# A change to a kernel

A Trainium2 kernel in raw Bass. Each change is traced through the code before it is run; then its result is given, and at the end why.

## The inputs

From the reference program:

~~~python
D_MODEL = 1024
BATCH = 1
SEQ = 2048
DEPTH = 1
D_MIX = D_MODEL
D_LRU = D_MIX // 2
D_HY = D_MIX - D_LRU
LRU_HEADS = 8
LRU_HEAD_DIM = D_LRU // LRU_HEADS
LRU_CONV = 4
LRU_C = 8.0
HY_ORDER = 2
HY_CONV = 3
HY_BANDS = 16
HY_EMB = 2 * HY_BANDS + 1
HY_FFN = 64
HY_FAST_DECAY_PCT = 0.3
HY_SLOW_DECAY_PCT = 1.5
HY_DECAY_TARGET = 1e-2
D_IN = 2 * D_LRU + (HY_ORDER + 1) * D_HY
N_GROUPS = 4
EXPERTS_PER_GROUP = 8
N_EXPERTS = N_GROUPS * EXPERTS_PER_GROUP
TOP_K = 2
D_EXPERT = D_MODEL // 2
MOE_BLOCK = 128
EPS = 1e-6
kernel_name = "hybrid_lru_hyena_hmoe_encoder"
~~~

The reference program's inputs, by name, type and shape:

~~~text
x: float32 [1, 2048, 1024]
norm_mix_g: float32 [1, 1024]
w_in: float32 [1, 1024, 2560]
lru_conv_w: float32 [1, 4, 512]
lru_conv_b: float32 [1, 512]
lru_wr_f: float32 [1, 8, 64, 64]
lru_br_f: float32 [1, 512]
lru_wi_f: float32 [1, 8, 64, 64]
lru_bi_f: float32 [1, 512]
lru_lambda_f: float32 [1, 512]
lru_wr_b: float32 [1, 8, 64, 64]
lru_br_b: float32 [1, 512]
lru_wi_b: float32 [1, 8, 64, 64]
lru_bi_b: float32 [1, 512]
lru_lambda_b: float32 [1, 512]
hy_conv_w: float32 [1, 3, 1536]
hy_conv_b: float32 [1, 1536]
hy_filt_w1: float32 [1, 33, 64]
hy_filt_b1: float32 [1, 64]
hy_filt_freq1: float32 [1, 64]
hy_filt_w2: float32 [1, 64, 64]
hy_filt_b2: float32 [1, 64]
hy_filt_freq2: float32 [1, 64]
hy_filt_w3: float32 [1, 64, 2048]
hy_skip: float32 [1, 2, 512]
grp_norm_lru_g: float32 [1, 512]
grp_norm_hy_g: float32 [1, 512]
w_out: float32 [1, 1024, 1024]
norm_ffn_g: float32 [1, 1024]
router_group_w: float32 [1, 1024, 4]
router_group_b: float32 [1, 4]
router_expert_w: float32 [1, 1024, 32]
router_expert_b: float32 [1, 32]
exp_w1: float32 [1, 32, 1024, 512]
exp_w3: float32 [1, 32, 1024, 512]
exp_w2: float32 [1, 32, 512, 1024]
norm_final_g: float32 [1024]
~~~

## The kernel

This version passes the check below. Parts that the changes do not touch are left out, as marked.

~~~python
import math
from contextlib import ExitStack
import numpy as np
import concourse.bass as bass
from concourse import mybir
from concourse.bass import ds
P = 128
SEQ, D = 2048, 1024
CH = 512
KC = D // P
CT = CH // P
NCHUNK = SEQ // 512
EPS = 1e-6
N = 2 * SEQ
R = 64
N1, N2 = P, N // P
HALF = N1 // 2
PAIRS = N2 // 2
# ... lines 19 to 22 left out
N_BLOCKS = SEQ * 2 // P + N_EXP
# ... lines 24 to 31 left out
    def __init__(self, eng, sem, base=0):
        self.eng, self.sem, self.base, self.n = eng, sem, base, 0
# ... lines 34 to 67 left out
            p.send(block)
    for p in reversed(phases):
        next(p, None)
def in_place(nc, ctx, name, shape):
# ... lines 72 to 78 stand in the diff
    C2 = float(np.float32(np.round((2 * math.pi - C1) * 2 ** 21) / 2 ** 21))
    C3 = 2 * math.pi - C1 - C2
# ... lines 81 to 96 stand in the diff
        ka, acc, kt0 = [kst[:, 3], split(ka1)], split(acc_flat), split(gain)
        skip = [dec[R * o:R * o + 1, 0, o, :] for o in range(2)]
        pair = lambda name: ctx.enter_context(nc.psum_tensor(name, [P, 2, CH], F32))
        pk, pa = [pair("fk0"), pair("fk1")], [pair("fp0"), pair("fp1")]
        flat = [pk[n // 2][:, n % 2, :] for n in range(4)]
        junk = pa[1].rearrange("p a n -> p (a n)")
        feats_in, vec_in, w2_in, gain_in, ident_in, f_in = (sem(n, 0) for n in ("feats_in", "vec_in", "w2_in", "gain_in", "ident_in", "f_in"))
        x_in, dec_in, kst_out = [sem(f"x_in{g}", 0) for g in range(GROUPS)], [sem(f"dec_in{s}", 0) for s in range(4)], [sem(f"kst_out{s}", 0) for s in range(3)]
# ... lines 105 to 113 stand in the diff
        tile = lambda j: kt[:, j % 4] if j else kt0
        x_t = dram["x"].rearrange("o (i p) d -> p (o i) d", p=P)
        block = sem.begin()
        @block.sync
        def _(sp):
# ... lines 119 to 121 left out
            for q, name in enumerate(("hy_filt_b1", "hy_filt_freq1", "hy_filt_b2", "hy_filt_freq2")):
# ... lines 123 to 128 left out
            sp.dma_start(ident[:, :], dram["ident"]).then_inc(ident_in, 16)
# ... lines 130 to 133 left out
            def store(i):
                sp.wait_ge(kst_ready, i + 1)
                sp.dma_start(dram["KA"][:, :, order[i], :].rearrange("o p c -> p o c"), kst[:, i % 3]).then_inc(kst_out[i % 3], 16)
            for j in range(N2):
                if j >= 4:
                    sp.wait_ge(k_ready, j - 3)
                sp.dma_start(dec[:, j % 4], dram["decay"][:, j]).then_inc(dec_in[j % 4], 16)
                if j >= 5:
                    store(j - 5)
# ... lines 143 to 150 stand in the diff
        def _(pool):
            pool.memset(w2[:, :], 0.0).then_inc(w2_zero, 1)
            pool.wait_ge(w2_zero, 1)
            pool.memset(ones[:, :], 1.0).then_inc(summed, 1)
# ... lines 155 to 161 stand in the diff
        def _(pe):
            pe.wait_ge(feats_in, 48)
            for n in range(4):
                pe.matmul(flat[n], w1[:, :], feats[:, n * CH:(n + 1) * CH], start=True, stop=True).then_inc(mlp_mm, 1)
            pe.wait_ge(w2_in, 32)
            pe.wait_ge(mlp_sin, 1)
            for n in range(4):
                pe.matmul(flat[n], w2[:, :], z1[:, n * CH:(n + 1) * CH], start=True, stop=True).then_inc(mlp_mm, 1)
            pe.wait_ge(ident_in, 16)
            pe.wait_ge(squares, NT)
            for i in range(NT):
# ... lines 173 to 175 left out
                for k in range(KC):
                    last = pe.transpose(pa[i % 2][:, k // 4, k % 4 * P:(k % 4 + 1) * P], X[:, i, k * P:(k + 1) * P], ident[:, :])
# ... lines 178 to 180 left out
            view = zz.rearrange("p (q l) -> p l q", l=N2)
            def generate(j):
                if j >= 2:
                    pe.wait_ge(k_ready, j - 1)
                for o in range(2):
                    for h in range(2):
                        rows, out = slice(R * h, R * h + R), slice(R * (h ^ o), R * (h ^ o) + R)
                        last = pe.matmul(pk[j % 2][out, o, :], view[rows, j], w3[rows, o, :], start=True, stop=True)
                last.then_inc(kgen, 1)
            def transform(i):
                j = order[i]
                if j:
                    pe.wait_ge(k_ready, j + 1)
                else:
                    pe.wait_ge(k0_ready, 2)
                if i >= 2:
                    pe.wait_ge(kst_ready, i - 1)
# ... lines 198 to 201 left out
                last.then_inc(fa_done, 1)
            generate(0)
            generate(1)
            for j in range(2, N2):
                generate(j)
                transform(j - 2)
            transform(N2 - 2)
# ... lines 209 to 220 stand in the diff
            for g in range(GROUPS):
                act.dma_start(X[:, g * per:(g + 1) * per, :], x_t[:, g * per:(g + 1) * per, :]).then_inc(x_in[g], 16)
            def square(first, last):
                for i in range(first, last):
# ... lines 225 to 228 left out
                    act.activation(junk, X[:, i, :], ACT.Square, accum_out=ssq[:, i:i + 1]).then_inc(squares, 1)
# ... lines 230 to 233 left out
            def turned(first, last):
                for i in range(first, last):
                    act.wait_ge(tp_ready, i + 1)
                    act.activation(X[:, i, :], pa[i % 2].rearrange("p a n -> p (a n)"), ACT.Copy).then_inc(evacuated, 1)
# ... lines 238 to 246 left out
            act.activation(zz[0:R, :], arg[0:R, :], ACT.Sin).then_inc(mlp_sin, 1)
            act.activation(zz[R:P, 1:SEQ][:, ::-1], arg[R:P, 1:SEQ], ACT.Sin).then_inc(mlp_sin, 1)
            turned(FIRST, NT)
            def magnitude(j):
# ... lines 251 to 267 stand in the diff
                    act.activation(h_hi[:, i, :], X[:, i, :], ACT.Copy).then_inc(high, 1)
            evacuate(N2 - 2)
            evacuate(N2 - 1)
        @block.vector
        def _(dve):
# ... lines 273 to 278 left out
            def reduce_range(layer):
                b, f = 2 * layer, 2 * layer + 1
                for n in range(4):
                    dve.wait_ge(mlp_mm, 4 * layer + n + 1)
                    last = dve.tensor_scalar(arg[:, n * CH:(n + 1) * CH], flat[n], vec[:, b:b + 1], vec[:, f:f + 1], ALU.add, ALU.mult)
                step(last)
                step(dve.tensor_scalar(rnd, arg, 1.0 / (2 * math.pi), MAGIC, ALU.mult, ALU.add))
                step(dve.tensor_scalar(rnd, rnd, MAGIC, None, ALU.subtract))
                for i, part in enumerate((C1, C2, C3)):
# ... lines 288 to 291 left out
            def normalise(first, last):
                for i in range(first, last):
                    dve.wait_ge(rstd_ready, i // (NT // 2) + 1)
                    dve.scalar_tensor_tensor(out=X[:, i, :], in0=X[:, i, :], scalar=rstd[:, i:i + 1], in1=gain[:, :],
                                             op0=ALU.mult, op1=ALU.mult).then_inc(xn_ready, 1)
            def low_part(i):
                dve.wait_ge(high, i + 1)
                dve.tensor_tensor(h_lo[:, i, :], X[:, i, :], h_hi[:, i, :].bitcast(F32), ALU.subtract).then_inc(low, 1)
            dve.memset(zz[R:P, 0:1], 0.0)
# ... lines 301 to 304 left out
            dve.wait_ge(mlp_sin, 1)
            reduce_range(1)
            normalise(FIRST, NT)
            for j in range(N2):
# ... lines 309 to 325 stand in the diff
            dve.wait_ge(skip_in, 32)
# ... lines 327 to 338 stand in the diff
            dve.reciprocal(invn[:, :, :], invn[:, :, :])
Q_CONV_W, Q_CONV_B, Q_BR, Q_BI, Q_LAM = 0, 4, (5, 7), (6, 8), (9, 10)
Q_HW, Q_HB, Q_GA, N_Q = 11, 20, 23, 25
Q_EXP = (25, 26)
def project_and_lru(nc, dram, h_hi, h_lo, invn, ident, ps, marks):
# ... lines 344 to 351 stand in the diff
        tst = sb("tst", [P, NT, P])
        spread_out, xraw, fs = sb("spread0", [P, 2, 4, 2, P]), sb("xraw", [P, 2 + SEQ + 1]), sb("fs0", [P, P])
        xc, T = hc[:, 0, :], [hraw[:, 0, 0:SEQ], hraw[:, 1, 0:SEQ]]
        I, Q = [spread_out.rearrange("p b l g n -> p (b l g n)"), hc[:, 1, :]], tst.rearrange("p t n -> p (t n)")
        G = I[0]
# ... lines 357 to 372 left out
        after = lambda f, n=3: 4 * f + n + 1
# ... lines 374 to 376 left out
        w_in, w_high, w_low = [sem(f"w_in{s}", 0) for s in range(2)], sem("w_high", 0), sem("w_low", 0)
# ... lines 378 to 384 left out
        w_v = dram["w_in"].rearrange("o (k p) n -> p (o k) n", p=P)
        def at_least(eng, s, count):
            if count > 0:
                eng.wait_ge(s, count)
        marks.update(xraw=xraw, WG=WG, fs=fs, mm_done=mm_done, evac=evac, tr_evac=tr_evac, xc_ready=xc_ready, sa_out=sa_out,
                     gates_done=after(gate_place[CT - 1] + 3), projected=after(place["g", CT - 1]))
        block = yield sem
        @block.sync
        def _(sp):
            def load_w(j):
                name, c = TILES[j]
                sp.dma_start(w_raw[:, j % 2], w_v[:, :, COLUMN[name] + c * P:COLUMN[name] + c * P + P]).then_inc(w_in[j % 2], 16)
            def load_gates(c):
                for g, name in enumerate(gates):
                    for h in range(2):
                        src = dram[name].rearrange("o h i j -> (o h) i j")[c * 2 + h]
                        sp.dma_start(WG[R * h:R * h + R, g, R * h:R * h + R], src).then_inc(wg_in, 16)
# ... lines 402 to 409 stand in the diff
            sp.wait_ge(zeroed, 1)
            for name, q in rows:
                a = dram[name]
                v = a.rearrange("o j (r p) -> (o j r) p", p=P) if len(a.shape) == 3 else a.rearrange("o (r p) -> (o r) p", p=P)
# ... lines 414 to 416 left out
            for j, t in enumerate(TILES):
# ... lines 418 to 420 left out
                if j + 2 < len(TILES):
                    load_w(j + 2)
# ... lines 423 to 441 left out
        def _(pe):
            def project(j):
                f, s = place[TILES[j]], j % 2
                pe.wait_ge(w_low, j + 1)
                for n in range(NCHUNK):
                    at_least(pe, evac, after(f - 1, n))
                    out = pj[n].rearrange("p (t q) -> p t q", q=P)
                    for k in range(KC):
                        cols = slice(k * P, k * P + P)
                        hi, lo = h_hi[:, 4 * n:4 * n + 4, cols], h_lo[:, 4 * n:4 * n + 4, cols]
                        for i, (w, h) in enumerate(((w_hi, hi), (w_hi, lo), (w_lo, hi))):
                            last = pe.matmul(out, w[:, s, k, :], h, start=(k == 0 and i == 0), stop=(k == KC - 1 and i == 2))
                    last.then_inc(mm_done, 1)
                    if j == 0 and n == 0:
                        pe.wait_ge(par_in, 16 * 12)
                        pe.transpose(tp[0][:, 0:P], prow[:, :], ident[:, :]).then_inc(pt_t, 1)
# ... lines 458 to 465 left out
            def transposes(s):
                pe.wait_ge(hc_ready, s + 1)
                v = hc[:, s % 2, :].rearrange("p (q l) -> p l q", l=NT)
                for b in range(4):
                    at_least(pe, tr_evac, group(s) + b - 3)
                    for q in range(4):
                        last = pe.transpose(tp[b][:, q * P:(q + 1) * P], v[:, 4 * b + q], ident[:, :])
# ... lines 473 to 498 left out
                    for g in range(4):
                        gate(GATED[TILES[j]], g)
        @block.scalar
# ... lines 502 to 508 stand in the diff
                    act.wait_ge(mm_done, after(f, n))
                    if bias is None:
                        ins = act.activation(out[:, 512 * n:512 * (n + 1)], pj[n], func)
                    else:
                        ins = act.activation(out[:, 512 * n:512 * (n + 1)], pj[n], func, bias=bias)
                    ins.then_inc(evac, 1)
            def evacuate_tile(j, out, func=ACT.Copy):
# ... lines 516 to 520 left out
            def evacuate_turned(s):
                if s % 3 == 1:
                    act.wait_ge(tr_done, s // 3 * PER_C + SPREAD + 8)
                else:
                    at_least(act, tst_out, 16 * (s // 3 * 2 + (s % 3) // 2))
                for b in range(4):
                    act.wait_ge(tr_done, group(s) + b + 1)
                    act.activation(tst[:, 4 * b:4 * b + 4, :], tp[b].rearrange("p (t n) -> p t n", n=P), ACT.Copy).then_inc(tr_evac, 1)
            def evacuate_spread(c):
                first = c * PER_C + SPREAD
                for b in range(4):
                    at_least(act, sa_out[b % 2], 32 * c + 16 * (b // 2))
                    for g in range(2):
                        act.wait_ge(tr_done, first + 2 * b + g + 1)
                        act.activation(spread_out[:, b % 2, :, g, :], tp[2 * b % 4 + g].rearrange("p (t n) -> p t n", n=P), ACT.Copy).then_inc(tr_evac, 1)
# ... lines 536 to 563 left out
            for j in range(12):
                if j == 11:
                    evacuate_tile(j, xraw[:, 2:2 + SEQ])
                else:
                    if j >= 2:
                        act.wait_ge(hc_ready, j - 1)
                    evacuate_tile(j, hraw[:, j % 2, 1:1 + SEQ])
# ... lines 571 to 574 left out
            evacuate_tile(12, hraw[:, 1, 1:1 + SEQ])
# ... lines 576 to 582 left out
            for c in range(CT):
# ... lines 584 to 587 left out
                if c + 1 < CT:
                    j = TILES.index(("x", c + 1))
                    f, out = place[TILES[j]], xraw[:, 2:2 + SEQ]
# ... lines 591 to 601 left out
        def _(dve):
            step = Steps(dve, steps)
            col = lambda q, c: PT[:, q, c:c + 1]
            dve.memset(xraw[:, 0:2], 0.0)
            dve.memset(xraw[:, 2 + SEQ:], 0.0)
            dve.memset(hraw[:, :, 0:1], 0.0)
            dve.memset(hraw[:, :, 1 + SEQ:], 0.0).then_inc(cleared, 1)
            def low(j):
                dve.wait_ge(w_high, j + 1)
                dve.tensor_tensor(w_lo[:, j % 2], w_raw[:, j % 2], w_hi[:, j % 2].bitcast(F32), ALU.subtract).then_inc(w_low, 1)
            by_parity = lambda a: a.rearrange("p (m g) -> p g m", g=2)
            def conv(out, raw, taps, q_w, stride, q_b, c, done, order=lambda a: a):
                step(dve.tensor_scalar(out, order(raw[:, 0:SEQ]), col(q_w, c), col(q_b, c), ALU.mult, ALU.add))
                for j in range(1, taps):
                    ins = dve.scalar_tensor_tensor(out=out, in0=order(raw[:, j:j + SEQ]), scalar=col(q_w + j * stride, c), in1=out,
                                                   op0=ALU.mult, op1=ALU.add)
                    if j < taps - 1:
# ... lines 619 to 669 left out
            step(dve.tensor_tensor(taps, taps, invn[:, :, :].unsqueeze(1).broadcast_to([P, 3, 2, CT]), ALU.mult))
            step(dve.tensor_tensor(PT[:, Q_HB + 1:Q_HB + 3, :], PT[:, Q_HB + 1:Q_HB + 3, :], invn[:, :, :], ALU.mult))
# ... lines 672 to 696 left out
def conv(nc, dram, h_at, ps, marks):
    with ExitStack() as ctx:
        sb = lambda name, shape, dt=F32: ctx.enter_context(nc.sbuf_tensor(name, shape, dt))
        sem = PhaseSemaphores(nc, ctx)
        K = 1024
        at = lambda name, shape, offset, dt=F32: nc.alloc_sbuf_tensor_at(name, shape, dt, offset=offset)
        fwd, inv = at("fwd_b", [P, N2, P], h_at), at("inv_b", [P, PAIRS, 2, P], h_at + 16 * K)
        arena, kin12 = at("arena", [P, 24 * CH], h_at + 32 * K), at("kin12", [P, 2, 2, CH], h_at + 80 * K)
        gate, z = at("gate", [P, NT, CH], h_at + 88 * K), at("z", [P, 4, CH], h_at + 120 * K)
        w_hi, w_lo = at("wo_hi", [P, KC, D], marks["w_at"], F32R), at("wo_lo", [P, KC, D], marks["w_at"] + 32 * K, F32R)
        w_raw = at("wo_raw", [P, KC, D], marks["w_at"] + 32 * K)
        marks["wo"] = w_hi, w_lo
        first, xraw, fs = marks["WG"], marks["xraw"], marks["fs"]
        ia = first[:, 2, 0:HALF]
        pairs = lambda first, n: arena[:, first * CH:(first + 2 * n) * CH].rearrange("p (s r n) -> p s r n", r=2, n=CH)
        zin12, qo, by_r, by_i, zs = pairs(0, 2), pairs(4, 2), pairs(12, 2), pairs(16, 2), pairs(20, 2)
        yr, yi = pairs(8, 1)[:, 0], pairs(10, 1)[:, 0]
        kin, zin = ([xraw[:, k * 2 * CH:(k + 1) * 2 * CH].rearrange("p (r n) -> p r n", n=CH), v[:, 0], v[:, 1]] for k, v in enumerate((kin12, zin12)))
        stage, spread_out = (arena[:, first * CH:(first + 12) * CH].rearrange("p (s a n) -> p s a n", s=3, n=CH) for first in (0, 12))
        pk, pz, pq = [ps[2], ps[0]], ps[3], ps[1]
# ... lines 717 to 724 left out
        i_mm, gated, w_high, w_low = (sem(n, 0) for n in ("i_mm", "gated", "wo_high", "wo_low"))
# ... lines 726 to 742 left out
        def _(sp):
# ... lines 744 to 752 left out
            def load_wo(b):
                sp.dma_start(w_raw[:, 2 * b:2 * b + 2, :], dram["w_out"].rearrange("o (k p) n -> p (o k) n", p=P)[:, 2 * b:2 * b + 2, :]).then_inc(wo_in[b], 16)
# ... lines 755 to 804 left out
        def _(pe):
            def k_product(n):
# ... lines 807 to 814 left out
                for r in range(2):
                    for t in range(2):
                        h = slice(t * HALF, t * HALF + HALF)
                        last = pe.matmul(pk[n % 2][h, r, :], forward(p, t, r), kin[n % 3][:, t, :], start=True, stop=True)
# ... lines 819 to 873 left out
            for l in range(NT + LAG):
                if l < NT:
                    collect(pq[:, l % 2, :], l)
                if l >= LAG:
                    spread((pz, *pk)[(l - LAG) % 3], l - LAG)
# ... lines 879 to 882 left out
        def _(act):
            def signal(n):
                for r in range(2):
# ... lines 886 to 888 left out
                    act.activation(zs[:, n % 2, r, :], pz[:, r, :], ACT.Copy).then_inc(zs_ready, 1)
            def result(n):
# ... lines 891 to 893 left out
                act.activation(qo[:, n % 2], pq[:, :, :], ACT.Copy).then_inc(q_evac, 1)
            def high(k):
                if k % 2 == 0:
                    act.wait_ge(wo_in[k // 2], 16)
                act.activation(w_hi[:, k, :], w_raw[:, k, :], ACT.Copy, scale=gAB[:, k // 4, k % 4:k % 4 + 1]).then_inc(w_high, 1)
# ... lines 899 to 908 left out
            for l in range(NT):
# ... lines 910 to 913 left out
                act.activation(spread_out[:, c % 3, l % 2 * 2, :], (pz, *pk)[l % 3][:, 0, :], ACT.Copy).then_inc(a_act, 1)
            blocks(1)
        @block.gpsimd
        def _(pool):
            for n in range(2 * PAIRS):
# ... lines 919 to 921 left out
                dif = pool.tensor_tensor(yr[:, n % 2, :], by_r[:, n % 2, 0, :], by_i[:, n % 2, 1, :], ALU.subtract)
# ... lines 923 to 928 left out
        def _(dve):
            def products(n):
                dve.wait_ge(k_mm, n + 1)
                for r, out in ((0, by_r), (1, by_i)):
# ... lines 933 to 936 left out
                    dve.tensor_tensor(out[:, n % 2], pk[n % 2][:, :, :], zs[:, n % 2, r, :].unsqueeze(1).broadcast_to([P, 2, CH]), ALU.mult).then_inc(prod, 1)
# ... lines 938 to 946 left out
            def low(k):
                dve.wait_ge(w_high, k + 1)
                dve.scalar_tensor_tensor(out=w_lo[:, k, :], in0=w_raw[:, k, :], scalar=gAB[:, k // 4, k % 4:k % 4 + 1], in1=w_hi[:, k, :].bitcast(F32),
                                         op0=ALU.mult, op1=ALU.subtract).then_inc(w_low, 1)
# ... lines 951 to 965 left out
            for l in range(NT + LAG):
                if l < NT:
                    apply_gate(pq[:, l % 2, :], l)
                if l >= LAG:
# ... lines 970 to 974 left out
                    dve.tensor_copy(spread_out[:, c % 3, t % 2 * 2 + 1, :], (pz, *pk)[t % 3][:, 1, :]).then_inc(a_dve, 1)
# ... lines 976 to 979 left out
            low(KC - 1)
        yield
def transform_tables():
    n = np.arange
    m, n2 = n(N1), n(N2)
# ... lines 985 to 987 left out
    B, Inv = np.zeros((HALF, 2, N2, 2, N2)), np.zeros((HALF, 2, N2, 2, N2))
    for j in range(1, HALF):
# ... lines 990 to 992 left out
        th = 2 * np.pi * np.outer(n2, j + N1 * n(N2)) / N
# ... lines 994 to 997 left out
    for s in range(1, N2):
        part, k = (0, N1 * s) if s < N2 // 2 else (1, HALF + N1 * (s - N2 // 2))
# ... lines 1000 to 1003 left out
    fwd = B.reshape(N2, 2, 2 * N2, 2, N2)
    full = np.zeros((N2, 2, 2 * N2, 2, 2, N2))
    inv = np.zeros((PAIRS, 2, 2, N2, 2, 2, 2 * N2))
    for jj in range(2):
        full[:, jj, :, :, jj] = fwd[:, jj]
        inv[:, :, jj, :, :, jj] = Inv.reshape(PAIRS, 2, 2, 2, N2, 2 * N2)[:, :, jj].transpose(0, 1, 3, 2, 4)
    f = np.float32
    pos, t = n(SEQ, dtype=f), np.linspace(0, 1, SEQ, dtype=f)
    bands = np.linspace(1e-4, 15, 16, dtype=f)
    ang = (f(2 * math.pi / SEQ) * pos)[:, None] * bands
    feats = np.concatenate([t[:, None], np.cos(ang), np.sin(ang)], -1).T
    deltas = np.abs(np.linspace(math.log(1e-2) / 1.5, math.log(1e-2) / 0.3, CH, dtype=f))
    back = np.concatenate([np.zeros(1, f), t[1:][::-1]])
    decay = np.exp(-np.concatenate([t, back])[:, None] * deltas).reshape(N1, N2, CH)
    out = dict(fa_filter=np.stack([F, np.roll(F, HALF, 0)], 1), fa_signal=np.concatenate([F[:HALF], F[:HALF]]), inv_a=IA,
               fwd_b=full.reshape(N2, P, P).transpose(1, 0, 2), inv_b=inv.reshape(PAIRS, P, 2, P).transpose(1, 0, 2, 3),
               feats=feats, decay=np.stack([decay, np.roll(decay, HALF, 0)], 2), ident=np.eye(P))
    return {k: np.ascontiguousarray(v, dtype=f) for k, v in out.items()}
def output_projection(nc, dram, LG, w_hi, w_lo, ident, tables):
    NL = N_GROUPS + N_EXP
    with ExitStack() as ctx:
        sb = lambda name, shape, dt=F32: ctx.enter_context(nc.sbuf_tensor(name, shape, dt))
        sem = PhaseSemaphores(nc, ctx)
        ia = sb("ia5", [P, HALF])
        stage, gate, z = sb("stage5", [P, 3, 4, CH]), sb("gate5", [P, 2, 4, CH]), sb("z5", [P, 2, CH])
        X2 = sb("X2", [P, 4, D])
        rw = sb("rw", [P, KC, NL])
        rb = sb("rb", [P, NL])
        gain = sb("gain_ffn", [P, D])
        ones = sb("ones5", [P, 2])
        yt = sb("yt", [P, 4, CH])
# ... lines 1035 to 1060 left out
        def at_least(eng, s, count):
            if count > 0:
                eng.wait_ge(s, count)
# ... lines 1064 to 1109 left out
        def _(pool):
            pool.memset(ones[:, :], 1.0).then_inc(ones_ready, 1)
# ... lines 1112 to 1118 left out
        def _(pe):
# ... lines 1120 to 1156 left out
            for t in range(NT):
# ... lines 1158 to 1160 left out
                pe.matmul(psq, sq[:, t % 2, 0:P], ones[:, :], start=True, stop=True).then_inc(ssq_mm, 1)
# ... lines 1162 to 1181 left out
        def _(act):
            def first_half(t):
# ... lines 1184 to 1188 left out
                act.activation(y_hi[:, s, 0, :], yt[:, t % 4, :], ACT.Copy).then_inc(ya_round, 1)
            def second_half(t):
# ... lines 1191 to 1195 left out
                act.activation(junk[:, 0:CH], z[:, s, :], ACT.Square, accum_out=st[:, s, 8:9]).then_inc(z_squared, 1)
                act.wait_ge(z_turned, t + 1)
                act.activation(y_hi[:, s, 1, :], pz[:, :], ACT.Copy).then_inc(zb_round, 1)
            def turned(t):
                for b in range(2):
                    act.wait_ge(tr, 2 * t + b + 1)
                    at_least(act, lg_mm, t)
                    act.activation(hT[:, 4 * b:4 * b + 4, :], by_k(pt[b]), ACT.Copy).then_inc(hT_ready, 1)
# ... lines 1204 to 1228 left out
        def _(dve):
# ... lines 1230 to 1239 left out
            def split_a(t):
# ... lines 1241 to 1243 left out
                dve.tensor_tensor(y_lo[:, s, 0, :], yt[:, t % 4, :], y_hi[:, s, 0, :].bitcast(F32), ALU.subtract).then_inc(ya_split, 1)
            def split_b(t):
                s = t % 2
                dve.wait_ge(zb_round, t + 1)
                dve.tensor_tensor(y_lo[:, s, 1, :], pz[:, :], y_hi[:, s, 1, :].bitcast(F32), ALU.subtract).then_inc(zb_split, 1)
# ... lines 1249 to 1251 left out
            for t in range(NT):
# ... lines 1253 to 1257 left out
                dve.tensor_scalar(st[:, s, 0:1], psq[:, 0:1], 1.0 / CH, EPS, ALU.mult, ALU.add).then_inc(ms, 1)
# ... lines 1259 to 1295 left out
def route(nc, LG, weight, idx, spot, nblk, tables, marks):
    NL = N_GROUPS + N_EXP
    FAR = 99.0
    with ExitStack() as ctx:
        sem = PhaseSemaphores(nc, ctx)
        cursor = dict(wy=marks["wy_at"], xg=marks["xg_at"])
        def put(where, name, shape, dt=F32):
            offset = -(-cursor[where] // 32) * 32
            cursor[where] = offset + math.prod(shape[1:]) * (2 if dt == F16 else 4)
            return nc.alloc_sbuf_tensor_at(name, shape, dt, offset=offset)
        tri, ones, pos8, thr, tok, line, again, pad = (tables[n] for n in ("tri", "ones", "pos8", "thr", "tok", "line", "again", "pad"))
# ... lines 1307 to 1309 left out
        sb = lambda name, shape, dt=F32: put("xg", name, shape, dt)
# ... lines 1311 to 1325 left out
        assert cursor["wy"] <= marks["wy_end"] and cursor["xg"] <= marks["xg_end"]
# ... lines 1327 to 1331 left out
        marks.update(idx_set=idx_set, weight_mm=weight_mm, weight_set=weight_set)
        block = yield sem
        @block.tensor
        def _(pe):
# ... lines 1336 to 1338 left out
            pe.matmul(pt[:, :], ones[:, :], rhs, start=True, stop=True).then_inc(counted, 1)
# ... lines 1340 to 1353 left out
        def _(act):
# ... lines 1355 to 1358 left out
            for c in range(2):
                act.wait_ge(hit, BASE + 2 * c + 2)
                act.activation(row[:, c, :, :], row16[:, c, :, :], ACT.Copy).then_inc(row_ready, 1)
        @block.vector
        def _(dve):
# ... lines 1364 to 1366 left out
            def first_max(x, m, c, onehot, n):
                place = pos8[:, 0:n].unsqueeze(1).broadcast_to([P, NT, n])
                step(dve.tensor_reduce(m[:, :], x, AX.X, ALU.max))
                tt(c, x, over_last(m[:, :], n), ALU.is_equal)
                tt(c, c, place, ALU.mult)
                step(dve.tensor_reduce(one1[:, :], c, AX.X, ALU.min))
# ... lines 1373 to 1376 left out
            dve.tensor_tensor(e4[:, :, :], lg, over_last(m4[:, :], 4), ALU.subtract).then_inc(e_ready, 1)
            tt(t32[:, :, :, :], le, over_last(o4[:, :, :], PER_GROUP), ALU.mult)
            step(dve.tensor_reduce(sel[:, :, :], t32.rearrange("p t g e -> p t e g"), AX.X, ALU.add))
# ... lines 1380 to 1382 left out
            dve.tensor_tensor(ex[:, :], m2[:, :], m1[:, :], ALU.subtract).then_inc(e_ready, 1)
            for i, o in enumerate((o1, o2)):
# ... lines 1385 to 1388 left out
            step(dve.tensor_reduce(gp[:, :], e4[:, :, :], AX.X, ALU.add))
# ... lines 1390 to 1399 left out
            step(dve.tensor_reduce(nb[:, :], over[:, :, :], AX.X, ALU.add))
# ... lines 1401 to 1405 left out
            tt(cum[:, :], cum[:, :], nb[:, :], ALU.subtract)
# ... lines 1407 to 1409 left out
            for i in range(2):
                tt(flat[i], flat[i], pos[:, :, :], ALU.mult)
                step(dve.tensor_reduce(sl[:, i, :], flat[i], AX.X, ALU.add))
# ... lines 1413 to 1423 left out
            step(dve.tensor_tensor(g_lo[:, :, :], gates[:, :, :], g_hi[:, :, :].bitcast(F32), ALU.subtract))
            def weigh(c):
                for part, g in enumerate((g_hi, g_lo)):
# ... lines 1427 to 1429 left out
            step(dve.tensor_scalar(idx[:, :], pr[:, 0:IDX_COLS], 1.0, 1.0, ALU.max, ALU.subtract))
# ... lines 1431 to 1439 left out
def experts(nc, dram, nblk, idx, spot, weight, ident, marks):
    with ExitStack() as ctx:
        sb = lambda name, shape, dt=F32: ctx.enter_context(nc.sbuf_tensor(name, shape, dt))
        sem = PhaseSemaphores(nc, ctx)
        FT = D_EXP // P
        SLABS = KC + FT
        PAIRS, H_PAIRS = SLABS // 2, KC // 2
        marks["raw_at"] = -(-nc.sbuf_base // 32) * 32
        raw = sb("w_raw", [P, SLABS, D])
        marks["wh_at"] = -(-nc.sbuf_base // 32) * 32
        wh = [sb("wh_hi", [P, KC, D], F32R), sb("wh_lo", [P, KC, D], F32R)]
        marks["wy_at"] = nc.sbuf_base
        wy = [sb("wy_hi", [P, 2 * FT, D], F32R), sb("wy_lo", [P, 2 * FT, D], F32R)]
        marks["wy_end"] = nc.sbuf_base
        cur, cur_spot = sb("curidx", [P, 1], I32), sb("curspot", [P, 1], I32)
        marks["xg_at"] = nc.sbuf_base
        xg = sb("xg", [P, D])
        x_hi, x_lo = sb("x_hi", [P, KC, P], F32R), sb("x_lo", [P, KC, P], F32R)
# ... lines 1458 to 1460 left out
        marks["xg_end"] = nc.sbuf_base
        bank = lambda name: ctx.enter_context(nc.psum_tensor(name, [P, 512], F32))
        p1, p3, pta = bank("p1"), bank("p3"), bank("pta")
        px, py = [bank("px0"), bank("px1")], [bank("pyy0"), bank("pyy1")]
# ... lines 1465 to 1469 left out
        rounded, lowered, used = sem("w_rnd"), sem("w_low"), sem("w_used")
# ... lines 1471 to 1495 left out
        def _(sp):
            with sp.Fori(0, N_EXP) as e:
                for j in range(SLABS):
                    sp.wait_ge(lowered, BASE + (e - 1) * PAIRS + j // 2 + 1)
                    parts = [("exp_w1", 0, j), ("exp_w3", 1, j)] if j < KC else [("exp_w2", 0, j - KC)]
# ... lines 1501 to 1542 left out
        def _(pe):
# ... lines 1544 to 1546 left out
            def products(acc, hi, lo, k, whi, wlo, n):
                for i, (x, w) in enumerate(((hi, whi), (hi, wlo), (lo, whi))):
                    mm = pe.matmul(acc[:, :], x[:, k, :], w, start=(k == 0 and i == 0), stop=(k == n - 1 and i == 2))
                return mm
            def transpose_x(B):
                pe.wait_ge(xg_in, B * 16 + 16)
                for h in range(2):
                    pe.wait_ge(xlo_ready, BASE + B * 2 + h - 1)
                    for k in range(4 * h, 4 * h + 4):
                        last = pe.transpose(px[h][:, (k % 4) * P:(k % 4 + 1) * P], xg[:, k * P:(k + 1) * P], ident[:, :])
                    last.then_inc(trx, 1)
            def transpose_a():
                for k in range(FT):
                    last = pe.transpose(pta[:, k * P:(k + 1) * P], a[:, k * P:(k + 1) * P], ident[:, :])
# ... lines 1561 to 1575 left out
            def body(e, B):
                pe.wait_ge(a_ready, BASE + B + 1)
                for k in range(KC):
# ... lines 1579 to 1582 left out
                    for acc, cols in ((p1, slice(0, D_EXP)), (p3, slice(D_EXP, 2 * D_EXP))):
                        mm = products(acc, x_hi, x_lo, k, wh[0][:, k, cols], wh[1][:, k, cols], KC)
# ... lines 1585 to 1594 left out
        def _(act):
            def split_x(B):
                for h in range(2):
                    act.wait_ge(trx, BASE + B * 2 + h + 1)
                    act.activation(x_hi[:, 4 * h:4 * h + 4, :], px[h].rearrange("p (k n) -> p k n", k=4), ACT.Copy).then_inc(xhi_ready, 1)
            def split_a(B):
                act.wait_ge(tra, BASE + B + 1)
                act.activation(a_hi[:, :, :], pta.rearrange("p (k n) -> p k n", k=FT), ACT.Copy).then_inc(ahi_ready, 1)
            def store_y(B):
                act.wait_ge(y_done, BASE + B + 1)
                act.wait_ge(y_added, BASE + B)
                for c in range(2):
                    copy = act.activation(yb[:, c * 512:(c + 1) * 512], py[c][:, :], ACT.Copy, scale=weight[:, ds(B, 1)])
                copy.then_inc(y_evac, 1)
            def split_w(e, B, r, some=range(PAIRS)):
                for pair in some:
                    j = 2 * pair
                    for slab in (j, j + 1):
                        act.wait_ge(raw_in[slab], BASE + (e + 1) * (32 if slab < KC else 16))
                    if pair < H_PAIRS:
                        act.wait_ge(used, BASE + B * KC + j + 2 - KC)
                        place = wh[0][:, j:j + 2, :]
                    else:
                        act.wait_ge(y_done, BASE + B + 1)
                        place = wy[0][:, r * FT + j - KC:r * FT + j - KC + 2, :]
                    act.activation(place, raw[:, j:j + 2, :], ACT.Copy).then_inc(rounded, 1)
# ... lines 1621 to 1625 left out
            def body(e, B):
                split_a(B)
                store_y(B)
                act.wait_ge(used, BASE + B * KC + KC)
# ... lines 1630 to 1638 left out
        def _(dve):
            def split_x(B):
                for h in range(2):
                    dve.wait_ge(xhi_ready, BASE + B * 2 + h + 1)
                    dve.tensor_tensor(x_lo[:, 4 * h:4 * h + 4, :], px[h].rearrange("p (k n) -> p k n", k=4),
                                      x_hi[:, 4 * h:4 * h + 4, :].bitcast(F32), ALU.subtract).then_inc(xlo_ready, 1)
            def split_a(B):
                dve.wait_ge(ahi_ready, BASE + B + 1)
                dve.tensor_tensor(a_lo[:, :, :], pta.rearrange("p (k n) -> p k n", k=FT), a_hi[:, :, :].bitcast(F32), ALU.subtract).then_inc(alo_ready, 1)
            def split_w(e, B, r, some=range(PAIRS)):
                for pair in some:
                    j = 2 * pair
                    dve.wait_ge(rounded, BASE + e * PAIRS + pair + 1)
                    hi, lo = (w[:, j:j + 2, :] if pair < H_PAIRS else v[:, r * FT + j - KC:r * FT + j - KC + 2, :] for w, v in zip(wh, wy))
                    dve.tensor_tensor(lo, raw[:, j:j + 2, :], hi.bitcast(F32), ALU.subtract).then_inc(lowered, 1)
# ... lines 1654 to 1669 left out
def final_norm(nc, dram, marks):
    with ExitStack() as ctx:
        sem = PhaseSemaphores(nc, ctx)
        at = lambda name, shape, offset: nc.alloc_sbuf_tensor_at(name, shape, F32, offset=offset)
# ... lines 1674 to 1722 left out
def routing_tables():
    tau, p = np.arange(NT), np.arange(P)
    return dict(tri=np.triu(np.ones((P, P), np.float32), 1), ones=np.ones((P, P), np.float32),
                pos8=np.broadcast_to(np.arange(8, dtype=np.float32) - 99, (P, 8)).copy(),
                thr=np.broadcast_to(P * np.arange(1, NT, dtype=np.float32), (P, NT - 1)).copy(),
                tok=(tau[None] * P + p[:, None] + 1).astype(np.float32), pad=(SEQ + 1 + p[:, None]).astype(np.float32), line=np.broadcast_to(np.arange(P, dtype=np.float32), (P, P)).copy(),
                again=np.broadcast_to(np.tile((tau > 0).astype(np.float32), N_EXP), (P, N_EXP * NT)).copy())
def build(nc, dram):
    for name, shape, dt in (("L", [2, P, NT, CH], F32), ("YT", [NT, P, CT, P], F32), ("KA", [2, P, N2, CH], F32), ("SA", [2, P, N2, CH], F32), ("SI", [2, P, N2, CH], F32),
                            ("H2", [SEQ, D], F32), ("X2", [NT + 1, P, D], F32)):
        dram[name] = nc.dram_tensor(f"scratch_{name}", shape, dt, kind="Internal").ap()
    with ExitStack() as ctx:
        sb = lambda stack, name, shape, dt=F32: stack.enter_context(nc.sbuf_tensor(name, shape, dt))
        ident = sb(ctx, "ident", [P, P])
        dram["gAB"] = gAB = sb(ctx, "gAB", [P, 2, CT])
        marks = {}
        with ExitStack() as phase:
            h_at = -(-nc.sbuf_base // 32) * 32
# ... lines 1741 to 1747 stand in the diff
        weight, idx, spot = sb(ctx, "weight", [P, IDX_COLS]), sb(ctx, "idx", [P, IDX_COLS], I32), sb(ctx, "spot", [P, IDX_COLS], I32)
        nblk = sb(ctx, "nblk", [P, 2, N_EXP], I32)
        tables = {name: sb(ctx, f"{name}_table", list(dram[name].shape)) for name in ("tri", "ones", "pos8", "thr", "tok", "line", "again", "pad")}
        output_projection(nc, dram, LG, *marks["wo"], ident, tables)
        routing, expert = route(nc, LG, weight, idx, spot, nblk, tables, marks), experts(nc, dram, nblk, idx, spot, weight, ident, marks)
        final = final_norm(nc, dram, marks)
        run_together(nc, routing, expert, final, allocate=(expert, routing, final))
_INS = ["x", "norm_mix_g", "w_in", "lru_conv_w", "lru_conv_b", "lru_wr_f", "lru_br_f", "lru_wi_f", "lru_bi_f", "lru_lambda_f",
# ... lines 1756 to 1759 left out
def kernel(**inputs):
# ... lines 1761 to 1765 left out
    arrays, dram = {}, {}
# ... lines 1767 to 1770 left out
        dram[name] = nc.dram_tensor(f"in_{name}_dram", a.shape, _mybir.dt.from_np(a.dtype), kind="ExternalInput").ap()
    dram["out"] = nc.dram_tensor("out_0_dram", (1, SEQ, D), F32, kind="ExternalOutput").ap()
# ... lines 1773 to 1775 left out
~~~

## The check

Each version is built for the chip and then run in the instruction-level simulator with its race detector on. The run must end, and the outputs must be finite and agree with the reference within bounds. A version can fail by a data race, a semaphore race, a deadlock, NaN or inf, wrong values, a read of memory that it has not written, or a refusal by the build. The simulator fills memory that was never written with NaN and refuses most reads of bytes that still belong to an earlier tile. The race detector takes semaphore waits and drains, with what follows from them, as order. Queue order serves between TensorE's matmuls and transposes, except in the row-tile case below; on another engine it does not order a compute instruction's write after an earlier compute instruction's read, whatever the distance. It also counts as data races, when nothing orders them, two engines on one PSUM bank and 32-partition quadrant, reads included; two matmuls from different row tiles of one tiling mode into one bank and quadrant; and two Pool instructions in which different Q7 cores both read or both write the same 16 partitions, the cores being counted from each operand's start partition. A wait on an engine's compute instruction covers its earlier compute instructions. Most reads of SBUF or PSUM bytes last written under another tensor's name are refused, padding included.

## Change 1, to the kernel above

~~~diff
--- before.py
+++ after.py
@@ -72,7 +72,7 @@
     offset = -(-nc.sbuf_base // 32) * 32
     low = ctx.enter_context(nc.sbuf_tensor(f"{name}_lo", shape, F32R))
     return low, nc.alloc_sbuf_tensor_at(f"{name}_raw", shape, F32, offset=offset)
-def norm_and_filters(nc, dram, h_hi, h_lo, X, invn, ident):
+def norm_and_filters(nc, dram, h_hi, h_lo, X, invn, ident, marks):
     GROUPS = 4
     MAGIC = 1.5 * 2.0 ** 23
     C1 = 6.28125
@@ -81,16 +81,19 @@
     with ExitStack() as ctx:
         sb = lambda name, shape, dt=F32: ctx.enter_context(nc.sbuf_tensor(name, shape, dt))
         sem = PhaseSemaphores(nc, ctx)
+        marks["w_at"] = -(-nc.sbuf_base // 32) * 32
+        ka1, acc_flat = sb("ka1", [P, 2 * CH]), sb("acc", [P, 2 * CH])
+        marks["w_raw_at"] = -(-nc.sbuf_base // 32) * 32
+        zz = sb("zz", [P, SEQ])
+        w_first = nc.alloc_sbuf_tensor_at("w_first", [P, 2, KC, P], F32, offset=marks["w_raw_at"])
         gain = sb("gain", [P, D])
         ssq, rstd = sb("ssq", [P, NT]), sb("rstd", [P, NT])
         w1, w2, vec = sb("w1", [33, P]), sb("w2", [P, P]), sb("vec", [P, 4])
-        zz = sb("zz", [P, SEQ])
         work, work2 = sb("work", [P, 2, SEQ]), sb("work2", [P, 2, SEQ])
         arg, rnd = work[:, 0, :], work[:, 1, :]
         feats, z1 = work2[0:33, 0, :], work2[:, 1, :]
         w3, fa, ones = sb("w3", [P, 2, CH]), sb("fa", [P, 2, P]), sb("ones", [P, P])
         dec = sb("dec", [P, 4, 2, CH])
-        ka1, acc_flat = sb("ka1", [P, 2 * CH]), sb("acc", [P, 2 * CH])
         split = lambda a: a.rearrange("p (o n) -> p o n", n=CH)
         kst = work.rearrange("p a (b o n) -> p (a b) o n", b=2, n=CH)
         kt = work2.rearrange("p a (b o n) -> p (a b) o n", b=2, n=CH)
@@ -105,9 +108,10 @@
         w2_zero, mlp_mm, arg_ready, mlp_sin = (sem(n, 0) for n in ("w2_zero", "mlp_mm", "arg_ready", "mlp_sin"))
         steps = sem("n_steps")
         squares, ms_ready, rstd_ready, xn_ready, tp_ready, evacuated = (sem(n, 0) for n in ("squares", "ms_ready", "rstd_ready", "xn_ready", "tp_ready", "evacuated"))
-        kgen, k_ready, abs_even, abs_odd, summed, fa_done, kst_ready = (sem(n, 0) for n in ("kgen", "k_ready", "abs_even", "abs_odd", "summed", "fa_done", "kst_ready"))
+        kgen, k_ready, abs_ready, summed, fa_done, kst_ready = (sem(n, 0) for n in ("kgen", "k_ready", "abs_ready", "summed", "fa_done", "kst_ready"))
         high, low, skip_in = sem("h_high", 0), sem("h_low", 0), sem("skip_in", 0)
-        norm_mm, norm_ready, k0_ready, inv_ready = (sem(n, 0) for n in ("norm_mm", "norm_ready", "k0_ready", "inv_ready"))
+        norm_mm, sums_mm, norm_ready, k0_ready, inv_ready = (sem(n, 0) for n in ("norm_mm", "sums_mm", "norm_ready", "k0_ready", "inv_ready"))
+        w_first_in = sem("w_first_in", 0)
         per = NT // GROUPS
         FIRST = 6
         order = [*range(1, N2), 0]
@@ -143,8 +147,13 @@
             sp.wait_ge(k_ready, N2 - 2)
             for o in range(2):
                 sp.dma_start(skip[o], dram["hy_skip"][:, o, :]).then_inc(skip_in, 16)
+            sp.wait_ge(kgen, N2)
+            w_v = dram["w_in"].rearrange("o (k p) n -> p (o k) n", p=P)
+            for j, column in enumerate((1024, 1536)):
+                sp.dma_start(w_first[:, j], w_v[:, :, column:column + P]).then_inc(w_first_in, 16)
             for i in range(N2 - 5, N2):
                 store(i)
+            sp.wait_ge(w_first_in, 32)
             for s in range(3):
                 sp.wait_ge(kst_out[s], 16 * len(range(s, N2, 3)))
         @block.gpsimd
@@ -155,7 +164,7 @@
             pool.wait_ge(summed, 1)
             pool.memset(acc, 0.0).then_inc(summed, 1)
             for j in range(N2):
-                pool.wait_ge((abs_even, abs_odd)[j % 2], j // 2 + 1)
+                pool.wait_ge(abs_ready, j + 1)
                 pool.wait_ge(summed, j + 2)
                 pool.tensor_tensor(acc, acc, ka[j % 2], ALU.add).then_inc(summed, 1)
         @block.tensor
@@ -209,12 +218,13 @@
             pe.wait_ge(k_ready, N2)
             pe.wait_ge(summed, N2 + 2)
             for o in range(2):
-                pe.matmul(pk[0][:, o, :], ones[:, :], acc[:, o, :], start=True, stop=True)
+                last = pe.matmul(pk[0][:, o, :], ones[:, :], acc[:, o, :], start=True, stop=True)
+            last.then_inc(norm_mm, 1)
             for o in range(2):
                 for c in range(CT):
                     place = (o * CT + c) * 2
                     last = pe.matmul(pk[1][:, 0, place:place + 2], acc[:, o, c * P:(c + 1) * P], ones[:, 0:2], start=True, stop=True)
-            last.then_inc(norm_mm, 1)
+            last.then_inc(sums_mm, 1)
             transform(N2 - 1)
         @block.scalar
         def _(act):
@@ -251,17 +261,17 @@
                 act.wait_ge(k_ready, j + 1)
                 if j >= 2:
                     act.wait_ge(summed, j + 1)
-                act.activation(ka[0], tile(j), ACT.Abs).then_inc(abs_even, 1)
+                act.activation(ka[j % 2], tile(j), ACT.Abs).then_inc(abs_ready, 1)
             def evacuate(i):
                 act.wait_ge(fa_done, i + 1)
                 if i >= 3:
                     act.wait_ge(kst_out[i % 3], 16 * (i // 3))
                 act.activation(kst[:, i % 3], pa[i % 2][:, :, :], ACT.Copy).then_inc(kst_ready, 1)
             magnitude(0)
+            magnitude(1)
             act.wait_ge(evacuated, NT)
             for j in range(2, N2):
-                if j % 2 == 0:
-                    magnitude(j)
+                magnitude(j)
                 evacuate(j - 2)
                 if j % 2 == 0 or j == N2 - 1:
                     i = min(j // 2 - 1, NT - 1) if j < N2 - 1 else NT - 1
@@ -309,17 +319,9 @@
                 dve.wait_ge(dec_in[j % 4], 16 * (j // 4) + 16)
                 dve.wait_ge(kgen, j + 1)
                 if j >= 5:
-                    if j % 2:
-                        dve.wait_ge(abs_odd, j // 2 - 1)
                     dve.wait_ge(fa_done, j - 4)
-                    if j % 2 == 0:
-                        dve.wait_ge(abs_even, j // 2 - 1)
+                    dve.wait_ge(abs_ready, j - 3)
                 dve.tensor_tensor(tile(j), pk[j % 2][:, :, :], dec[:, j % 4], ALU.mult).then_inc(k_ready, 1)
-                if j % 2:
-                    dve.wait_ge(k_ready, j + 1)
-                    if j >= 3:
-                        dve.wait_ge(summed, j + 1)
-                    dve.scalar_tensor_tensor(out=ka[1], in0=tile(j), scalar=-1.0, in1=tile(j), op0=ALU.mult, op1=ALU.max).then_inc(abs_odd, 1)
                 if j >= 4 and j % 2 == 0:
                     low_part(j // 2 - 2)
             dve.wait_ge(norm_mm, 1)
@@ -327,12 +329,13 @@
             for o in range(2):
                 dve.scalar_tensor_tensor(out=skip[o], in0=pk[0][R * o:R * o + 1, o, :], scalar=EPS, in1=skip[o], op0=ALU.add, op1=ALU.mult).then_inc(norm_ready, 1)
             dve.wait_ge(norm_ready, 2)
-            dve.wait_ge(abs_even, 1)
+            dve.wait_ge(abs_ready, 1)
             for o in range(2):
                 first = kt0[R * o:R * o + 1, o, :]
                 dve.tensor_tensor(first, first, skip[o], ALU.add).then_inc(k0_ready, 1)
             for i in range(NT - 2, NT):
                 low_part(i)
+            dve.wait_ge(sums_mm, 1)
             sums = pk[1][:, 0, 0:4 * CT].rearrange("p (o c two) -> p o c two", o=2, two=2)[:, :, :, 0]
             dve.tensor_scalar(invn[:, :, :], sums, EPS, None, ALU.add).then_inc(inv_ready, 1)
             dve.wait_ge(inv_ready, 1)
@@ -344,8 +347,9 @@
     with ExitStack() as ctx:
         sb = lambda name, shape, dt=F32: ctx.enter_context(nc.sbuf_tensor(name, shape, dt))
         sem = PhaseSemaphores(nc, ctx)
-        marks["w_at"] = -(-nc.sbuf_base // 32) * 32
+        assert marks["w_at"] == -(-nc.sbuf_base // 32) * 32
         w_hi = sb("wp_hi", [P, 2, KC, P], F32R)
+        assert marks["w_raw_at"] == -(-nc.sbuf_base // 32) * 32
         w_lo, w_raw = in_place(nc, ctx, "wp", [P, 2, KC, P])
         hraw = sb("hraw", [P, 2, 1 + SEQ + 1])
         hc = sb("hc", [P, 2, SEQ])
@@ -402,8 +406,6 @@
             def store_y(c):
                 sp.wait_ge(y_ready, c + 1)
                 sp.dma_start(dram["YT"][:, :, c, :].rearrange("t p n -> p t n"), Q.rearrange("p (t n) -> p t n", n=P)).then_inc(y_out, 16)
-            load_w(0)
-            load_w(1)
             rows = [("lru_conv_w", Q_CONV_W), ("lru_conv_b", Q_CONV_B), ("lru_br_f", 5), ("lru_bi_f", 6),
                     ("lru_br_b", 7), ("lru_bi_b", 8), ("lru_lambda_f", 9), ("lru_lambda_b", 10),
                     ("hy_conv_w", Q_HW), ("hy_conv_b", Q_HB), ("grp_norm_lru_g", Q_GA), ("grp_norm_hy_g", Q_GA + 1)]
@@ -502,7 +504,7 @@
         def _(act):
             col = lambda q, c: PT[:, q, c:c + 1]
             def high(j):
-                act.wait_ge(w_in[j % 2], 16 * (j // 2) + 16)
+                at_least(act, w_in[j % 2], 16 * (j // 2))
                 act.activation(w_hi[:, j % 2], w_raw[:, j % 2], ACT.Copy).then_inc(w_high, 1)
             def evacuate(f, out, func=ACT.Copy, bias=None, chunks=range(NCHUNK)):
                 for n in chunks:
@@ -1741,7 +1743,7 @@
             h_hi = sb(phase, "h_hi", [P, NT, D], F32R)
             h_lo, X = in_place(nc, phase, "h", [P, NT, D])
             invn = sb(phase, "invn", [P, 2, CT])
-            norm_and_filters(nc, dram, h_hi, h_lo, X, invn, ident)
+            norm_and_filters(nc, dram, h_hi, h_lo, X, invn, ident, marks)
             ps = [phase.enter_context(nc.psum_tensor(f"ps{n}", [P, 2, CH], F32)) for n in range(4)]
             run_together(nc, project_and_lru(nc, dram, h_hi, h_lo, invn, ident, ps, marks), conv(nc, dram, h_at, ps, marks))
         LG = sb(ctx, "LG", [P, NT, N_GROUPS + N_EXP])
~~~

### Trace

**Step 1. The hunks in order.**
- `norm_and_filters` gains `marks`.
- `ka1` and `acc` move to the phase base. `marks["w_at"]`, `marks["w_raw_at"]` and `zz` follow, and `w_first` is laid by address over `zz`.
- Semaphores: `abs_even`/`abs_odd` become `abs_ready`; `sums_mm` and `w_first_in` are new.
- SP: after `kgen` reaches N2, two DMAs fill `w_first`, and a wait for 32 stands before the end.
- Pool: waits on `abs_ready`.
- PE: `norm_mm` now follows the first pair of matmuls, and `sums_mm` follows the column sums in `pk[1]`.
- ACT: `magnitude` handles every j, into `ka[j % 2]`.
- DVE: its own absolute value is dropped, `abs_ready` is awaited, and `sums_mm` is awaited before `sums`.
- `project_and_lru`: two asserts on addresses; `load_w(0)` and `load_w(1)` removed; `high` waits one load fewer.
- `build` passes `marks`.

**Step 2. Addresses.** `ka1` and `acc` are 2·512·4 = 4096 bytes each, so `w_raw_at` is `w_at` + 8192. In the projection phase `w_hi` is `[P, 2, KC, P]`, 2·8·128·4 = 8192 bytes. Both functions begin from the same stack base, since the first phase's `ExitStack` has closed, so both asserts hold on the printed lines. `zz` is 2048·4 = 8192 bytes, and `w_first` is also 8192, so it covers `zz` exactly and touches neither `gain` nor `acc`. Tensors were only reordered, so the space total does not grow.

**Step 3. Does the DMA into `w_first` trample a live `zz`?** Readers of `zz` are the matmuls of `generate(j)` through `view[rows, j]`, and each call ends `last.then_inc(kgen, 1)`. SP waits `kgen` ≥ 32, which `generate(31)` supplies. A wait on an engine's compute instruction covers its earlier compute instructions, so all 32 generations are finished. `zz`'s writers must precede those reads; their wait in PE is among left-out lines, and the diff leaves it alone. The overwrite is ordered.

**Step 4. Can that SP wait jam the stores?** SP has issued stores 0 to 26 by j = 31. `generate(31)` follows `transform(28)` on PE, which needs `kst_ready` ≥ 27, hence `evacuate(26)`. That needs `kst_out[2]` ≥ 16·8 = 128, from stores 2, 5, …, 23, eight of them, all issued. `transform(28)` also needs `k_ready` ≥ 30, so tile 29, whose DVE wait `fa_done` ≥ 25 is met by earlier transforms. Nothing there waits on stores 27 to 31, so SP advances.

**Step 5. `magnitude` for every j.** j = 0: waits `k_ready` 1, writes `ka[0]`. j = 1: waits 2, writes `ka[1]`. j = 2: waits `summed` ≥ 3; Pool's memsets give 2 and its trip 0 gives 3, so the reader of `ka[0]` is done. j = 17: `summed` ≥ 18, which is Pool trip 15, the last reader of `ka[1]`. j = 31: `summed` ≥ 32, trip 29. Pool trip j waits `abs_ready` ≥ j + 1, and ACT raises it in order of j. No slot is overwritten early.

**Step 6. DVE tile reuse after the removed waits.** `tile(j)` for j ≥ 5 overwrites `tile(j - 4)`. Its readers are ACT's Abs, closed by `abs_ready` ≥ j − 3, and PE's transform: `fa_done` ≥ j − 4 covers transforms 0 to j − 5, and `order` makes those tiles 1 to j − 4. At j = 5 the counts are 2 and 1; at j = 31 they are 28 and 27. The removed `dve.wait_ge(k_ready, j + 1)` guarded only DVE's own deleted read. The older DVE write into the slot is ordered through ACT, which waited `k_ready` before raising `abs_ready`. At j = 4 slot 0 was never a tile, because tile 0 lives in `kt0`.

**Step 7. Is there a cycle between ACT and DVE?** At ACT trip j, `magnitude(j)` needs tile j, which needs `kgen` j + 1, `fa_done` j − 4 and `abs_ready` j − 3, all from earlier trips. `evacuate(j - 2)` needs `transform(j - 2)`, which needs tile j − 1. DVE's `low_part(0)` at j = 4 needs `high` 1, which ACT produces in trip 2. The chain moves.

**Step 8. The split norm signals.** After `norm_mm`, DVE reads `pk[0]` while PE may write `pk[1]`. Each is `[P, 2, CH]` F32, two banks of 2 KiB, so the banks differ. `dve.wait_ge(sums_mm, 1)` stands before the read of `pk[1]`. PE's write of `pk[1]` follows `pe.wait_ge(k_ready, N2)`, so DVE has finished reading tile 31. PE then enters `transform(N2 - 1)`, which needs `k0_ready` 2; DVE gives that before it waits `sums_mm`. No conflict is found. DVE's `abs_ready` ≥ 1 still protects `kt0` against `magnitude(0)`.

**Step 9. Counts in the projection.** `high(0)` and `high(1)` ask for 0, so they do not wait. `high(2)` asks `w_in[0]` ≥ 16, and the first load raised on it is now `load_w(2)`. `high(3)` likewise uses `load_w(3)`. Landing of the first two slabs is covered by `sp.wait_ge(w_first_in, 32)` before the earlier block ends, and the full count is the one at which the Trainium skill's DMA page says data has landed. The block boundary's ordering is in left-out lines. Whether columns 1024 and 1536 match `TILES[0]` and `TILES[1]` is not printed.

**Step 10. Under which name are the first slabs read?** The writes are `sp.dma_start(w_first[:, j], ...)`, on the tensor allocated as `"w_first"`. The read is `act.activation(w_hi[:, j % 2], w_raw[:, j % 2], ACT.Copy)`, where `in_place(nc, ctx, "wp", ...)` creates `w_raw` by `nc.alloc_sbuf_tensor_at(f"{name}_raw", ...)`, so `"wp_raw"`. The handle `w_first` is not passed on; only the address sits in `marks`. With `load_w(0)` and `load_w(1)` gone, no printed line writes those bytes as `wp_raw` before `high(0)`: the next, `load_w(2)`, comes later for slot 0.

The check refuses most reads of bytes last written under another tensor's name. Here the last writer is `w_first` for both slots, so `high(0)` reads another tensor's bytes. Do existing aliases escape? `conv` reaches `xraw`, `fs` and `WG` through their original handles, and `h_lo` is written under its own name before use. This access does not escape in that way.

**Step 11. Weighing.** The filter phase traces clean for order, slots, banks and progress. The values in the bytes may well be right, yet the name under which they are read is wrong on every schedule, at ACT's first weight copy. The forecast is a refused read of memory holding another tensor's data, in `high(0)`.

Verdict before the run: it reads memory that it has not written, or goes out of bounds (chance of passing: 6 in 100).

### Result

The version read memory that it had not written, or went out of bounds.

~~~text
RuntimeError: Attempt to read data for sbuf tensor wp_raw_1424 (id: 30) accessed memory that's potentially conflicting with
  - w_first_50 (line 88, 
~~~

## Trying a fix

Step 10 found it: `wp_raw` in the message is the tensor `high(0)` reads, and `w_first` at line 88 is the one the early DMAs wrote. `low(0)` reads `w_raw` too. One handle must serve loads and both readers, so `marks` has to carry `w_first`.

~~~diff
--- before.py
+++ after.py
@@ -87,4 +87,5 @@
         zz = sb("zz", [P, SEQ])
         w_first = nc.alloc_sbuf_tensor_at("w_first", [P, 2, KC, P], F32, offset=marks["w_raw_at"])
+        marks["w_first"] = w_first
         gain = sb("gain", [P, D])
         ssq, rstd = sb("ssq", [P, NT]), sb("rstd", [P, NT])
@@ -351,5 +352,5 @@
         w_hi = sb("wp_hi", [P, 2, KC, P], F32R)
         assert marks["w_raw_at"] == -(-nc.sbuf_base // 32) * 32
-        w_lo, w_raw = in_place(nc, ctx, "wp", [P, 2, KC, P])
+        w_lo, w_raw = sb("wp_lo", [P, 2, KC, P], F32R), marks["w_first"]
         hraw = sb("hraw", [P, 2, 1 + SEQ + 1])
         hc = sb("hc", [P, 2, SEQ])
~~~

`high`, `low` and every later `load_w` now use the tensor that the early DMAs wrote, at the same address as `wp_lo`, so names agree for slabs 0 and 1 and for all later ones. Stack space is unchanged, and `marks["wo"]` already carries an address-placed handle past its phase. What remains open is whether columns 1024 and 1536 match the first two `TILES`, and whether left-out lines order the block boundary; both seem likely. Chance of passing: 85 in 100.

The patched version passed the check.

The pass confirms that one handle for loads and readers satisfies the check; it was not run on a chip. The patch only quiets the check: addresses, copies and waits stay the same, and it gives up no part of the change. "One handle must serve loads and both readers" is too strong: `load_w(2)` and later loads could keep `w_raw` if their readers did. The forecast guessed at left-out lines for the columns and block boundary.

## Why change 1 failed

The rule that decides the case comes from the check's text: most reads of SBUF or PSUM bytes last written under another tensor's name are refused. Before the change, `load_w(0)` and `load_w(1)` wrote the first two slabs through `w_raw`, the handle that `high` and `low` read, so writer and reader shared one name.

On a chip the bytes are the same: both tensors are `[P, 2, KC, P]` F32 at an offset held equal by the assert, and `sp.wait_ge(w_first_in, 32)` waits for both loads in full. Only the checker objects, as far as the printed code shows; no chip run was made.

The trace in hindsight. The forecast was right. Step 10 decided it, by following the name from the DMA's destination to ACT's source operand. Step 1 misstates one order: it has `marks["w_at"]` follow `ka1` and `acc`, while the diff records it before them, as step 2 assumes. Steps 3 and 9 lean on left-out lines: the order in which PE waits for `zz`'s writers, the order at the block boundary, and whether columns 1024 and 1536 belong to `TILES[0]` and `TILES[1]`. The patched version keeps these lines and agrees with the reference, so the columns and the simulator's ordering are settled there. Step 10 spoke of `high(0)` alone; `low` read the same slabs as `wp_raw` too.

To carry over. When a load is moved into an earlier phase through a second tensor laid at the same address, check that every reader of those bytes up to their next write, here both `high` and `low` on the first two slabs, uses the handle that the load wrote; equal addresses do not satisfy this check.
